# A change to a kernel

A Trainium2 kernel in raw Bass. Each change is traced through the code before it is run; then its result is given, and at the end why.

## The inputs

From the reference program:

~~~python
D_MODEL = 1024
BATCH = 1
SEQ = 512
DEPTH = 1
DEC_BATCH = 8
DEC_SEQ = 1
PAST_LEN = 4096
PAGE_SIZE = 128
D_MIX = D_MODEL
D_SSM = D_MIX // 2
D_GMLP = D_MIX - D_SSM
SSM_GROUP = 16
N_SSM_GROUPS = D_SSM // SSM_GROUP
SSM_STATE = 64
CHUNK = 128
N_GMLP_HEADS = 4
GMLP_HEAD = D_GMLP // N_GMLP_HEADS
N_EXPERT_GROUPS = 4
EXPERTS_PER_GROUP = 8
N_EXPERTS = N_EXPERT_GROUPS * EXPERTS_PER_GROUP
TOP_K_INNER = 2
D_EXPERT = D_MODEL // 2
D_IN = 2 * D_SSM + 2 * D_GMLP
EPS = 1e-6
DT_MIN = 1e-3
DT_MAX = 1e-1
kernel_name = 'hymba_s5_gmlp_hmoe_step'
~~~

The reference program's inputs, by name, type and shape:

~~~text
x_prompt: float32 [1, 512, 1024]
x_sample: float32 [8, 1, 1024]
state_ssm_re: float32 [1, 8, 32, 64]
state_ssm_im: float32 [1, 8, 32, 64]
norm1_g: float32 [1, 1024]
w_in: float32 [1, 1024, 2048]
lam_re: float32 [1, 32, 64]
lam_im: float32 [1, 32, 64]
log_dt: float32 [1, 32]
ssm_b_re: float32 [1, 32, 64, 16]
ssm_b_im: float32 [1, 32, 64, 16]
ssm_c_re: float32 [1, 32, 16, 64]
ssm_c_im: float32 [1, 32, 16, 64]
ssm_d: float32 [1, 32, 16]
gmlp_norm_g: float32 [1, 4, 128]
gmlp_w_s: float32 [1, 4, 128, 128]
gmlp_b_s: float32 [1, 4, 128]
out_norm_ssm_g: float32 [1, 512]
out_norm_gmlp_g: float32 [1, 512]
w_out: float32 [1, 1024, 1024]
norm2_g: float32 [1, 1024]
w_router_group: float32 [1, 1024, 4]
b_router_group: float32 [1, 4]
w_router_expert: float32 [1, 1024, 32]
b_router_expert: float32 [1, 32]
w_gate: float32 [1, 32, 1024, 512]
w_up: float32 [1, 32, 1024, 512]
w_down: float32 [1, 32, 512, 1024]
final_norm_g: float32 [1024]
~~~

## The kernel

This version passes the check below. Parts that the changes do not touch are left out, as marked.

~~~python
import itertools
import math
from contextlib import ExitStack
import concourse.bass as bass
from concourse import mybir
D = 1024
DS = 512
NP_, NS = 512, 8
NTOK = NP_ + NS
NT = 5
ROWS = [128, 128, 128, 128, NS]
KD = D // 128
NQ, NST = 16, 128
T = 4
NB = NP_ // T
UC = NB + 2 * NS
YC = NB + NS
NH = 4
NG, EPG, NE = 4, 8, 32
DE = 512
C = 64
NX = 2 * NTOK // C
# ... lines 23 to 33 left out
def build(nc, a, o):
    f32, i32, bf16 = mybir.dt.float32, mybir.dt.int32, mybir.dt.bfloat16
    ALU, ACT, AX = mybir.AluOpType, mybir.ActivationFunctionType, mybir.AxisListType
    ctx = ExitStack()
    with ctx:
        def sb(name, shape, dt=f32):
            return ctx.enter_context(nc.sbuf_tensor(name, shape, dt))
        def sem(name):
            return ctx.enter_context(nc.semaphore(name))
        hn2_d = nc.dram_tensor("hn2_d", (NTOK, D), f32, kind="Internal").ap()
        y2_d = nc.dram_tensor("y2_d", (2 * NTOK, D), f32, kind="Internal").ap()
# ... lines 45 to 52 left out
        def view(at, *shape):
            n = math.prod(shape)
            v = mem[:, ARENA + at:ARENA + at + n]
            names = "abcde"[:len(shape)]
            if len(shape) == 1:
                return v
            return v.rearrange(f"p ({' '.join(names)}) -> p {' '.join(names)}",
                               **dict(zip(names, shape)))
# ... lines 61 to 97 left out
        hn2T = view(8808, KD, 128)
        hn2 = view(9832, 2, D)
        x2 = view(12288, NT, D)
        gfb = view(18432, D)
        xg = view(19456, 2, D)
        xgT = view(21504, 2, KD, C)
        hT = view(22528, 2, 4, C)
        yst = cut(0, 2, D)
        gated = cut(2048, 2, DE)
# ... lines 107 to 113 stand in the diff
        g1 = tiny[:, 18:26]
        gab = tiny[:, 26:34]
        ss = tiny[:, 34:66].rearrange("p (a n) -> p a n", a=4)
        fx = tiny[:, 66:71]
        epsc = tiny[:, 71:72]
        ones = tiny[:, 72:74]
        g2 = tiny[:, 84:92]
        rab = tiny[:, 74:84].rearrange("p (t j) -> p t j", j=2)
# ... lines 122 to 137 left out
        def small(at, *shape):
            return view(23808 + at, *shape)
        def as_bf16(v):
            return v.bitcast(bf16)
# ... lines 142 to 147 left out
        tbl = small(0, NE, 2)[0:C].bitcast(i32)
# ... lines 149 to 151 left out
        igx = small(104, 2)[0:C].bitcast(i32)
        cw = small(106, 2, NT)
# ... lines 154 to 157 left out
        Wp, Wq, Wr, Wm = (small(226 + 10 * k, NT, 2) for k in range(4))
# ... lines 159 to 161 left out
        ex = small(310, NT, NG + 1)
        row_oh = as_bf16(small(376, NT * C)).rearrange("p (t j c) -> p t j c", t=NT, j=2)
        oh12 = small(696, NT, 2, NE)
        brb = small(336, 36)
        xxg = view(17408, D)
        xyst = xxg
        xhT = view(23040, 4, C)
        xxgT = view(23296, KD, C)
        xsg = view(23296, DE)
        xhh = xsg
        xprod = view(17408, 2 * NT, NE)
        xtile = view(17728, 3, 2 * NT)
        xoh = as_bf16(view(17760, NT * (NX + 1))).rearrange("p (k x) -> p k x", k=2 * NT)
        xentry = as_bf16(view(17856, 2 * NT * (NX + 1))).rearrange("p (k x w) -> p k x w", k=2 * NT, w=2)
        xrow = view(18048, 4, NE)
        vi = sb("vi", [128, C])
        iot = vi[:, :]
        ids = view(18176, 4, 2 * NE)[0:C]
        ohb = sb("ohb", [128, NT, 32], bf16)
        trib = sb("trib", [128, 128], bf16)
# ... lines 182 to 187 stand in the diff
        w_full = [sem(f"w_full{s}") for s in range(NSLOT)]
        lam_in, bc_in, c_in, h0_in, ws_in, misc_in, g1_in = map(
            sem, "lam_in bc_in c_in h0_in ws_in misc_in g1_in".split())
        st_out = sem("st_out")
        consts, zs_zero, u_zero, ws_masked, pool_step = map(
            sem, "consts zs_zero u_zero ws_masked pool_step".split())
        dve_step, act_step = sem("dve_step"), sem("act_step")
        lraw_rdy, lam_ps, small_ps, small_ev = map(
            sem, "lraw_rdy lam_ps small_ps small_ev".split())
        xsq, ms_rdy, rms_rdy, x_scaled, xT_ps, hn_copied = map(
            sem, "xsq ms_rdy rms_rdy x_scaled xT_ps hn_copied".split())
        pre_v, pre_a = sem("pre_v"), sem("pre_a")
        lp_rdy, qt_rdy, rot_rdy, ptst_rdy = map(sem, "lp_rdy qt_rdy rot_rdy ptst_rdy".split())
        xa_ps, u_copied, zp_ps, zs_copied, zT_ps, zT_used = map(
            sem, "xa_ps u_copied zp_ps zs_copied zT_ps zT_used".split())
        in_ps, in_ev = sem("in_ps"), sem("in_ev")
        pt_ps, pt_copied, m_ps, m_copied, v_ps, v_copied = map(
            sem, "pt_ps pt_copied m_ps m_copied v_ps v_copied".split())
        turned_im, h_rdy, hout_ps, hout_copied = map(
            sem, "turned_im h_rdy hout_ps hout_copied".split())
        y_ps, y_ev, ya_rdy, s_ps, yb_rdy, vbn, sq_rdy = map(
            sem, "y_ps y_ev ya_rdy s_ps yb_rdy vbn sq_rdy".split())
        gq, gr = sem("gq"), sem("gr")
        sum_ps, srow_rdy, rab_ps, rab_ms, rab_rt = map(
            sem, "sum_ps srow_rdy rab_ps rab_ms rab_rt".split())
        o_ps, o_ev, o_sc = sem("o_ps"), sem("o_ev"), sem("o_sc")
        n2sq, n2rt, hn2_rdy, rest_in, x2T_ps, x2T_ev, lg_ps, lg_ev, wr_rdy, rt_rdy = map(
            sem, "n2sq n2rt hn2_rdy rest_in x2T_ps x2T_ev lg_ps lg_ev wr_rdy rt_rdy".split())
        hn2_out = [sem(f"hn2_out{u}") for u in range(2)]
        ex_in, ex_out, oh_rdy, pre_ps, tot_ps, slot_rdy, tbl_ps, tbl_rdy = map(
            sem, "ex_in ex_out oh_rdy pre_ps tot_ps slot_rdy tbl_ps tbl_rdy".split())
        iota_rdy, vals_rdy, xslot_rdy, xtbl_ps, xtbl_rdy = map(
            sem, "iota_rdy vals_rdy xslot_rdy xtbl_ps xtbl_rdy".split())
        gu_used, gu_half, ig_rdy, is_rdy = map(sem, "gu_used gu_half ig_rdy is_rdy".split())
        xx_ig, xx_in, xx_T, xx_Tev, xx_gu, xx_sg, xx_h, xx_hT, xx_hTev, xx_dn, xx_y0, xx_y1, xx_out = map(
            sem, ("xx_ig xx_in xx_T xx_Tev xx_gu xx_sg xx_h xx_hT xx_hTev xx_dn xx_y0 xx_y1 xx_out").split())
        xg_in = [sem(f"xg_in{u}") for u in range(2)]
        y_out = [sem(f"y_out{u}") for u in range(2)]
# ... lines 226 to 232 stand in the diff
        w_gu = a["w_gu"]
# ... lines 234 to 240 stand in the diff
        def as4(s):
            return ring[:, s, :].rearrange("p (k n) -> p k n", k=4)
        def by_pair(ps):
            return ps[:, :, :].rearrange("p a (b c) -> p (a b) c", c=256)
        def x_rows(t):
            return T4[:, t, :] if t < 4 else xs4[0:NS]
# ... lines 247 to 249 left out
        def u_copy(ql, e):
            src = psB[32 * ql:32 * ql + 32, :, :].rearrange("p m (b j) -> p j m b", j=T)[:, 3 - e]
            dst = U[32 * e:32 * e + 32, :, 0:NB].rearrange("p (m l) b -> p l m b", l=4)[:, ql]
            return dst, src
        def stored(eng, n, u):
            if not isinstance(n, int) or n > 0:
                eng.wait_ge(y_out[u], n * 16)
        @block.sync
        def _(sp):
            def unit(s, src):
                sp.dma_start(src[0], src[1]).then_inc(w_full[s], 16)
# ... lines 261 to 295 left out
            sp.dma_start(o[6].rearrange("o b l n -> (o b l) n"), vbs[0:NS]).then_inc(st_out, 16)
            sp.wait_ge(hout_copied, 1)
            for j, src in enumerate((hout[0:NQ, 0, :], hout[NQ:2 * NQ, 0, :], hout[:, 1, :], hout[:, 2, :])):
                sp.dma_start(o[2 + j][0].rearrange("b (q g) s -> (b q) (g s)", g=2), src).then_inc(st_out, 16)
            sp.wait_ge(y_ps, 4)
            for t in range(NT):
                sp.dma_start(x2[0:ROWS[t], t, :], xsrc(t)).then_inc(x_in[t], 16)
            sp.wait_ge(s_ps, NH)
            sp.dma_start(g2, a["norm2_g"]).then_inc(rest_in, 16)
            sp.dma_start(gfb, a["final_norm_g"].unsqueeze(0).to_broadcast([128, D])).then_inc(rest_in, 16)
            sp.dma_start(wr, a["w_router"]).then_inc(rest_in, 16)
            sp.dma_start(brb[:, 0:NG], a["b_router_group"].to_broadcast([128, NG])).then_inc(rest_in, 16)
            sp.dma_start(brb[:, NG:], a["b_router_expert"].to_broadcast([128, NE])).then_inc(rest_in, 16)
# ... lines 309 to 311 left out
            load(0, 0)
            sp.wait_ge(st_out, 16 * 5)
            sp.wait_ge(yb_rdy, 5)
# ... lines 315 to 320 stand in the diff
            sp.wait_ge(o_ev, 4)
            load(2, 0)
            load(2, 1)
# ... lines 324 to 327 left out
            for e in range(3, 6):
                if e == 3:
                    sp.wait_ge(gu_half, 1)
                else:
                    sp.wait_ge(gu_used, e - 2)
                load(e, 0)
                sp.wait_ge(gu_used, e - 2)
                load(e, 1)
                sp.wait_ge(dn_ps, e - 2)
                load(e, 2)
            with sp.Fori(1, (NE - 5) // 3) as i:
                for g in range(3):
                    e = i * 3 + (3 + g)
                    sp.wait_ge(gu_used, i * 3 + (g + 1))
                    for j in range(2):
                        sp.dma_start(ring[:, 3 * g + j, :], w_gu[bass.ds(e * 2 + j, 1)].rearrange("e p n -> p (e n)")).then_inc(w_full[3 * g + j], 16)
                    sp.wait_ge(dn_ps, i * 3 + (g + 1))
                    sp.dma_start(ring[:, 3 * g + 2, :], w_dn[bass.ds(e, 1)].rearrange("e p n -> p (e n)")).then_inc(w_full[3 * g + 2], 16)
            for e in range(NE - 2, NE):
                sp.wait_ge(gu_used, e - 2)
                load(e, 0)
# ... lines 349 to 356 stand in the diff
                    sp.dma_start(yin[0:ROWS[t], 2 * t + c, :], y2_d[r0:r0 + ROWS[t], :]).then_inc(y_in[t], 16)
            for n, t in enumerate(LAST_ORDER):
                sp.wait_ge(f_done, n + 1)
                dst = o[0][0, t * 128:(t + 1) * 128, :] if t < 4 else o[1].rearrange("b l d -> (b l) d")
                sp.dma_start(dst, x2[0:ROWS[t], t, :]).then_inc(f_out, 16)
            sp.wait_ge(f_out, 16 * NT)
        @block.scalar
        def _(act):
            A = nc.scalar.activation
            steps = [0]
            def link(ins):
                steps[0] += 1
                ins.then_inc(act_step, 1)
                act.wait_ge(act_step, steps[0])
# ... lines 371 to 373 left out
            def root(t):
                act.wait_ge(xsq, t + 1)
                r = ROWS[t]
                A(st[0:r, 8 + t:9 + t], st[0:r, t:t + 1], ACT.Sqrt, scale=1.0 / D, bias=epsc[0:r, :]).then_inc(rms_rdy, 1)
            for t in range(NT):
                act.wait_ge(x_in[t], 16)
                A(junk[t][0:ROWS[t]], x_rows(t), ACT.Square, accum_out=st[0:ROWS[t], t:t + 1]).then_inc(xsq, 1)
# ... lines 381 to 437 left out
            for ql in range(4):
                act.wait_ge(y_ps, ql + 1)
                for i in range(T):
                    dst = mixT[32 * ql:32 * ql + 32, 0:4, 0:NP_].rearrange("p m (b i) -> p i m b", i=T)[:, i]
                    bank = 2 * (ql % 2)
                    src = by_pair(psB)[32 * i:32 * i + 32, 2 * bank:2 * bank + 4, 0:NB]
                    A(dst, src, ACT.Gelu)
                src = by_pair(psB)[0:32, 2 * bank:2 * bank + 4, NB:YC]
# ... lines 446 to 469 left out
            def normed(n, t):
                r = ROWS[t]
                act.wait_ge(rt_rdy, n + 1)
                A(hn2[0:r, n % 2, :], x2[0:r, t, :], ACT.Copy, scale=ss[0:r, 3, t:t + 1]).then_inc(hn2_rdy, 1)
                act.wait_ge(hn2_rdy, n + 1)
                act.dma_start(hn2_d[t * 128:t * 128 + r, :], hn2[0:r, n % 2, :]).then_inc(hn2_out[n % 2], 16)
            def x2T_copy(n, t):
                act.wait_ge(x2T_ps, n + 1)
                r = ROWS[t]
                ps = (psB, psA)[t % 2]
                A(hn2T[:, :, 0:r], ps[:, 0:2, :].rearrange("p a (b n) -> p (a b) n", n=128)[:, :, 0:r], ACT.Copy).then_inc(x2T_ev, 1)
# ... lines 481 to 494 left out
            x2T_copy(4, 3)
            normed(4, 3)
            act.wait_ge(ex_in, 1)
# ... lines 498 to 503 stand in the diff
                A(sg[64:128, u, :], ps[0:64, 1, :], ACT.Silu).then_inc(sg_rdy, 1)
                if before:
# ... lines 506 to 518 stand in the diff
                ps = (psA, psB)[u]
                act.wait_ge(hT_ps, s + 1)
                A(hT[:, u, :, :], ps[:, 2, 0:256].rearrange("p (k c) -> p k c", k=4), ACT.Copy).then_inc(hT_ev, 1)
                act.wait_ge(dn_ps, s + 1)
                stored(act, n_stored, u)
                A(yst[0:C, u, 0:512], ps[0:64, 3, :], ACT.Copy).then_inc(y0_ev, 1)
            tile_step(0, 0, 0, before=False, own=True)
            tile_step(1, 0, 1, before=False, own=True)
            tile_step(2, 0, 0, before=False)
# ... lines 528 to 548 stand in the diff
            V = nc.vector
            steps = [0]
            def link(ins):
                steps[0] += 1
                ins.then_inc(dve_step, 1)
                dve.wait_ge(dve_step, steps[0])
            def tt(out, x, y, op):
                return V.tensor_tensor(out, x, y, op)
# ... lines 557 to 565 left out
            def hnT_copy(t):
                dve.wait_ge(xT_ps, t + 1)
                r = ROWS[t]
                for j in range(2 if t < 4 else 1):
                    nk = 4 if t < 4 else 8
                    src = psA[:, 2 * (t % 2) + j, 0:nk * r].rearrange("p (k n) -> p k n", k=nk)
# ... lines 572 to 640 left out
            for r in range(2):
                for par in range(2):
                    src = psA[:, 2 + r, :].rearrange("p (q g h) -> p g q h", g=2, h=16)[64 * par:64 * par + 64, par]
# ... lines 644 to 668 left out
            for e, at in ((3, NB), (0, NB + NS)):
                for ql in range(4):
                    src = psA[32 * ql:32 * ql + 32, 1, 0:32].rearrange("p (m n) -> p m n", m=4)
# ... lines 672 to 750 left out
            for h in range(NH):
# ... lines 752 to 756 left out
                V.tensor_scalar(yb, ub, gab[:, 4 + h:5 + h], None, ALU.mult).then_inc(yb_rdy, 1)
            ubs = uT[:, :, NP_:NTOK]
            link(tt(ubs, vsT, ubs, ALU.mult))
            tt(mixT[:, 4:8, NP_:NTOK], ubs, gab[:, 4:8].unsqueeze(2).to_broadcast([128, NH, NS]), ALU.mult).then_inc(yb_rdy, 1)
# ... lines 761 to 763 left out
            for g in range(4):
                ins = V.tensor_copy(rab[32 * g:32 * g + NS, 4, 0:1], psA[32 * g:32 * g + NS, 1 if g < 2 else 0, 68:69])
# ... lines 766 to 769 left out
            dve.wait_ge(rest_in, 16 * 5)
            link(tt(wr, wr, g2.unsqueeze(2).to_broadcast([128, KD, 36]), ALU.mult))
            dve.wait_ge(st_out, 16 * 5)
            V.memset(LG, 0.0)
            V.memset(rs[:, :, :], 0.0)
            V.memset(m8, 0.0)
            V.memset(Wq, 0.0)
            V.memset(one32, 1.0)
            V.memset(oh12, 0.0).then_inc(wr_rdy, 1)
            dve.wait_ge(iota_rdy, 1)
            dve.wait_ge(vals_rdy, 1)
            link(V.tensor_scalar(thr, iot[:, 0:8], 1.0, float(C), ALU.add, ALU.mult))
            hi, lo = vals[:, :, :, 0], vals[:, :, :, 1]
            link(V.tensor_scalar(hi, rowid, 0.125, -0.4375, ALU.mult, ALU.add))
# ... lines 784 to 786 left out
            def root(n, t):
                r = ROWS[t]
                dve.wait_ge(n2rt, n + 1)
                V.reciprocal(ss[0:r, 3, t:t + 1], ss[0:r, 1, t:t + 1]).then_inc(rt_rdy, 1)
# ... lines 791 to 833 left out
            for n, t in enumerate(ORDER):
                ps = (psB, psA)[t % 2]
# ... lines 836 to 877 left out
            tt(ex[:, :, NG], m8[:, :, 1], m8[:, :, 0], ALU.subtract).then_inc(ex_in, 1)
# ... lines 879 to 894 left out
            link(tt(xoh, iot[:, 0:NX + 1].unsqueeze(1).to_broadcast([128, 2 * NT, NX + 1]),
                    tile.unsqueeze(2).to_broadcast([128, 2 * NT, NX + 1]), ALU.is_equal))
            tt(xentry, xoh.unsqueeze(3).to_broadcast([128, 2 * NT, NX + 1, 2]),
               vals.rearrange("p t j w -> p (t j) w").unsqueeze(2).to_broadcast([128, 2 * NT, NX + 1, 2]), ALU.mult).then_inc(xslot_rdy, 1)
            def xT_copy(s, u):
                dve.wait_ge(xgT_ps, s + 1)
                tt(xgT[:, u], (psA, psB)[u][:, 0, :].rearrange("p (k c) -> p k c", k=KD),
                   g2.unsqueeze(2).to_broadcast([128, KD, C]), ALU.mult).then_inc(xgT_ev, 1)
            def tail(s, n_stored, u):
# ... lines 904 to 909 stand in the diff
                V.tensor_tensor(hh[0:64, u, :], sg[64:128, u, :], ps[64:128, 1, :], ALU.mult).then_inc(h_done, 1)
                if not last:
                    xT_copy(s + 1, 1 - u)
                if before:
# ... lines 914 to 927 stand in the diff
            rows_of(tblx, psA[:, 3, 128:512], NX + 1).then_inc(xtbl_rdy, 1)
            xT_copy(0, 0)
            dve.wait_ge(xtbl_rdy, 1)
            dve.wait_ge(ex_out, 1)
            link(V.tensor_reduce(R(1), ex[:, :, 0:NG], AX.X, ALU.add))
            link(V.reciprocal(R(2), R(1)))
# ... lines 934 to 964 stand in the diff
            steps = [0]
            def link(ins):
                steps[0] += 1
                ins.then_inc(pool_step, 1)
                pool.wait_ge(pool_step, steps[0])
            def tt(out, x, y, op):
                return G.tensor_tensor(out, x, y, op)
            link(G.memset(ident[:, :], 0.0))
            link(G.affine_select(out=ident[:, :], in_=ident[:, :], compare_op=ALU.not_equal, fill=1.0, base=0,
# ... lines 974 to 979 left out
            G.memset(trib[:, :], 1.0).then_inc(consts, 1)
            link(G.memset(PTst, 0.0))
            link(G.memset(QT, 0.0))
            G.memset(MT, 0.0).then_inc(consts, 1)
            G.memset(U[:, :, NB:UC], 0.0).then_inc(u_zero, 1)
            pool.wait_ge(ws_in, 16)
            G.affine_select(out=Ws, in_=Ws, compare_op=ALU.is_ge, fill=0.0, base=0,
                            pattern=[[0, NH], [-1, 128]], channel_multiplier=1).then_inc(ws_masked, 1)
# ... lines 988 to 990 left out
            G.iota(iot, [[1, C]], base=0, channel_multiplier=0, allow_small_or_imprecise_dtypes=True).then_inc(iota_rdy, 1)
# ... lines 992 to 1031 left out
            for h in range(2):
# ... lines 1033 to 1035 left out
                if h:
                    pool.wait_ge(h_rdy, 1)
                link(tt(S(2), q8(VH[:, 1])[:, :, 0:NB], q8(rot[:, 0]), ALU.mult))
                link(tt(S(3), q8(VH[:, 0])[:, :, 0:NB], q8(rot[:, 1]), ALU.mult))
# ... lines 1040 to 1045 stand in the diff
            ins.then_inc(vals_rdy, 1)
            pool.wait_ge(tbl_rdy, 1)
            pool.wait_ge(hn2_out[0], 48)
            pool.wait_ge(hn2_out[1], 32)
            def gather(dst, rows_ap):
                return G.indirect_dma_start(out=dst, out_offset=None, in_=hn2_d[:, :],
                                            in_offset=bass.IndirectOffsetOnAxis(ap=rows_ap, axis=0),
                                            bounds_check=NTOK - 1, oob_is_err=False)
            def scatter(src, rows_ap):
                return G.indirect_dma_start(out=y2_d[:, :], out_offset=bass.IndirectOffsetOnAxis(ap=rows_ap, axis=0),
                                            in_=src, in_offset=None, bounds_check=2 * NTOK - 1, oob_is_err=False)
            def wait_before(signal, count):
                count = count if isinstance(count, int) else pool.to_reg(count)
                pool.wait_ge(tbl_rdy, 1)
                pool.wait_ge(signal, count)
            def fetch_first(s):
                gather(xg[0:C, s, :], tbl[:, s, 0:1]).then_inc(xg_in[s], 16)
            def fetch(s, u):
                G.tensor_copy(ig[:, u:u + 1], tbl[:, bass.ds(s, 1), 0]).then_inc(ig_rdy, 1)
                wait_before(ig_rdy, s - 1)
                gather(xg[0:C, u, :], ig[:, u:u + 1]).then_inc(xg_in[u], 16)
            def store(s, n_stored, u):
                stored(pool, n_stored, u)
                G.tensor_copy(isc[:, u:u + 1], tbl[:, bass.ds(s, 1), 1]).then_inc(is_rdy, 1)
                wait_before(y0_ev, s + 1)
                pool.wait_ge(y1_ev, s + 1)
                pool.wait_ge(is_rdy, s + 1)
                scatter(yst[0:C, u, :], isc[:, u:u + 1]).then_inc(y_out[u], 16)
            def fetch_further(x):
# ... lines 1075 to 1080 stand in the diff
                    fetch(s + 2, u)
                if before:
# ... lines 1083 to 1095 stand in the diff
                        fetch_further(x1)
                if own:
# ... lines 1098 to 1103 stand in the diff
                fetch_further(0)
            tile_step(0, 0, 0, before=False, own=True)
            tile_step(1, 0, 1, before=False, own=True)
            tile_step(2, 0, 0, before=False)
            with pool.Fori(1, NE // 2 - 2) as i:
                tile_step(i * 2 + 1, i, 1)
# ... lines 1110 to 1121 stand in the diff
                return nc.tensor.matmul(out, lhsT, rhs, start=start, stop=stop, skip_group_check=True)
            def tr(out, in_):
                p = in_.shape[0]
                b0 = in_.base_partition() if callable(in_.base_partition) else in_.base_partition
                return nc.tensor.transpose(out, in_, ident[b0:b0 + p, b0:b0 + p])
            pe.wait_ge(consts, 1)
            for t in range(NT):
                r = ROWS[t]
# ... lines 1130 to 1141 left out
            tr(psB[:, 3, 0:48], lraw).then_inc(lam_ps, 1)
# ... lines 1143 to 1257 left out
            def out_proj(n, t, part=None):
                ps = (psB, psA)[t % 2]
# ... lines 1260 to 1272 left out
            def router(n, t):
                r = ROWS[t]
                ps = (psB, psA)[t % 2]
# ... lines 1276 to 1354 left out
            def x_T(out, x):
                for k in range(KD):
                    ins = tr(out[:, C * k:C * k + C], x[:, 128 * k:128 * k + 128])
                return ins
            def gate_up(out, xT, g, n, halfway=None):
                for k in range(KD):
                    if k == 4 and halfway:
                        halfway()
                    if k % 4 == 0:
                        pe.wait_ge(w_full[3 * g + k // 4], (n + (1 + PRIOR[3 * g + k // 4])) * 16)
                    w = as8(3 * g + k // 4)
                    mm(out[0:64], xT[:, k, :], w[:, k % 4, :], k == 0, k == KD - 1)
                    ins = mm(out[64:128], xT[:, k, :], w[:, 4 + k % 4, :], k == 0, k == KD - 1)
                return ins
            def h_T(out, h):
                for k in range(4):
                    ins = tr(out[:, C * k:C * k + C], h[:, 128 * k:128 * k + 128])
                return ins
            def down(out, hT_, g, n):
                pe.wait_ge(w_full[3 * g + 2], (n + (1 + PRIOR[3 * g + 2])) * 16)
                for k in range(4):
                    for h in range(2):
                        ins = mm(out[64 * h:64 * h + 64], hT_[:, k, :], as4(3 * g + 2)[:, k, 512 * h:512 * h + 512], k == 0, k == 3)
                return ins
            def wait_before(signal, count):
# ... lines 1380 to 1385 stand in the diff
                g_before, n, n_before = (g - 1) % 3, i * 2 + j // 3, i * 2 + (j - 1) // 3
                pe.wait_ge(xgT_ev, s + 1)
                if split:
                    x0, x1 = x0_first, x1_first
                def half_used(none_left):
                    with pe.If(none_left):
                        pe.drain().then_inc(gu_half, 1)
                gate_up(ps[:, 1, :], xgT[:, u], g, n, (lambda: half_used(x0 >= x1)) if split else None).then_inc(gu_ps, 1)
                if before:
                    wait_before(h_done, s)
                    h_T(other[:, 2, :], hh[0:64, 1 - u, :]).then_inc(hT_ps, 1)
                if not last:
                    wait_before(xg_in[1 - u], (i * 3 + ((j + 1) // 2 + 1)) * 16)
                    x_T(other[:, 0, :], xg[0:C, 1 - u, :]).then_inc(xgT_ps, 1)
                if before:
                    pe.wait_ge(hT_ev, s)
                    down(other[:, 3, :], hT[:, 1 - u], g_before, n_before).then_inc(dn_ps, 1)
                if not split:
                    x0 = pe.value_load(xb[0:1, bass.ds(s, 1)], min_val=0, max_val=NX)
# ... lines 1405 to 1425 stand in the diff
                    pe.wait_ge(hT_ev, s + 1)
                    down(ps[:, 3, :], hT[:, u], g, n).then_inc(dn_ps, 1)
            further_table()
            x0_first = pe.value_load(xb[0:1, 0:1], min_val=0, max_val=NX)
# ... lines 1430 to 1436 stand in the diff
                for j in range(3, 9):
# ... lines 1438 to 1448 stand in the diff
          'b_router_expert', 'w_gu', 'w_down', 'final_norm_g']
_OUTS = [(1, NP_, D), (NS, 1, D), (1, 1, 32, 64), (1, 1, 32, 64), (1, NS, 32, 64), (1, NS, 32, 64), (1, NS, 1, DS)]
def kernel(**inputs):
    import numpy as np
# ... lines 1453 to 1473 left out
~~~

## The check

Each version is built for the chip and then run in the instruction-level simulator with its race detector on. The run must end, and the outputs must be finite and agree with the reference within bounds. A version can fail by a data race, a semaphore race, a deadlock, NaN or inf, wrong values, a read of memory that it has not written, or a refusal by the build. The simulator fills memory that was never written with NaN and refuses most reads of bytes that still belong to an earlier tile.

## Change 1, to the kernel above

~~~diff
--- before.py
+++ after.py
@@ -107,7 +107,7 @@
         sg, hh = gated, gated
         yin = ring[:, 0:3, :].rearrange("p s (c n) -> p (s c) n", n=D)
         ident = sb("ident", [128, 128])
-        tiny = sb("tiny", [128, 92])
+        tiny = sb("tiny", [128, 96])
         sel = tiny[:, 0:8]
         ldt = tiny[0:48, 8:10]
         w00 = tiny[:, 10:18].rearrange("p (h w) -> p h w", w=2)
@@ -182,6 +182,13 @@
         oneb = sb("oneb", [128, 128], bf16)
         iof = iot[:, 0:NE]
         xb = sb("xb", [1, NE + 1], i32)
+        zeros = yst[:, 0, :]
+        ylast = yst[64:128, 1, :]
+        picks = yst[64:128, 0, 0:NTOK]
+        tokens = yst[64:128, 1, 0:NTOK]
+        of_last = view(22368, 2, NT, 2)
+        cw3 = as_bf16(view(22392, NT * 2 * 2)).rearrange("p (t j w) -> p t j w", t=NT, j=2)
+        tok_cw = tiny[64:128, 92:94]
         psA = ctx.enter_context(nc.psum_tensor("psA", [128, 4, 512], f32))
         psB = ctx.enter_context(nc.psum_tensor("psB", [128, 4, 512], f32))
         x_in = [sem(f"x_in{t}") for t in range(NT)]
@@ -226,7 +233,9 @@
         xgT_ps, xgT_ev, gu_ps, sg_rdy, h_done, hT_ps, hT_ev, dn_ps, y0_ev, y1_ev = map(
             sem, "xgT_ps xgT_ev gu_ps sg_rdy h_done hT_ps hT_ev dn_ps y0_ev y1_ev".split())
         y_in = [sem(f"y_in{t}") for t in range(NT)]
-        f_scaled, f_first, f_sum, f_rt, f_done, f_out = map(sem, "f_scaled f_first f_sum f_rt f_done f_out".split())
+        zero_rdy, zero_out, tokens_rdy, cw3_rdy, cw_ps, picks_rdy, rest_out, y_last = map(
+            sem, "zero_rdy zero_out tokens_rdy cw3_rdy cw_ps picks_rdy rest_out y_last".split())
+        f_acc, f_ps, f_sum, f_sq, f_rt, f_done, f_out = map(sem, "f_acc f_ps f_sum f_sq f_rt f_done f_out".split())
         block = ctx.enter_context(nc.Block())
         w_in_q = a["w_in"][0].rearrange("(p k) n -> p k n", k=KD)
         w_out_v = a["w_out"][0].rearrange("(k p) n -> p k n", p=128)
@@ -234,7 +243,9 @@
         w_dn = a["w_down"]
         XA, GA, UB, VB = range(4)
         ORDER = (0, 1, 2, 4, 3)
-        LAST_ORDER = (4, 0, 1, 2, 3)
+        LAST_ORDER = (0, 1, 2, 4, 3)
+        LAST_PS = {0: psA[:, 0:2, :], 1: psA[:, 2:4, :], 2: psB[:, 0:2, :], 4: psB[0:NS, 2:4, :], 3: psA[:, 0:2, :]}
+        KEPT = (2, 3)
         PRIOR = [2, 2, 2] + [0] * 6
         def as8(s):
             return ring[:, s, :].rearrange("p (k n) -> p k n", k=KD)
@@ -315,6 +326,9 @@
             sp.wait_ge(sq_rdy, 9)
             for j in range(3):
                 load(1, j)
+            sp.wait_ge(zero_rdy, 1)
+            sp.dma_start(y2_d[0:1024, :].rearrange("(a p) n -> p a n", p=128), zeros.unsqueeze(1).to_broadcast([128, 8, D])).then_inc(zero_out, 16)
+            sp.dma_start(y2_d[1024:2 * NTOK, :], zeros[0:2 * NTOK - 1024]).then_inc(zero_out, 16)
             sp.wait_ge(o_ps, NT)
             load(0, 1)
             load(0, 2)
@@ -349,8 +363,9 @@
                 load(e, 1)
                 sp.wait_ge(dn_ps, e - 2)
                 load(e, 2)
-            for u in range(2):
-                sp.wait_ge(y_out[u], 16 * NE // 2)
+            sp.wait_ge(rest_out, 1)
+            sp.wait_ge(y_out[0], 16 * (NE // 2))
+            sp.wait_ge(y_out[1], 16 * (NE // 2 - 1))
             for t in LAST_ORDER:
                 for c in range(2):
                     r0 = c * NTOK + t * 128
@@ -498,6 +513,14 @@
             A(ex[:, :, :], ex[:, :, :], ACT.Exp).then_inc(ex_out, 1)
             A(fx[:, 0:1], epsc[:, :], ACT.Silu)
             act.wait_ge(xtbl_rdy, 1)
+            def further(x0, x1, other):
+                with act.If(x0 < x1), act.Fori(x0, x1) as x:
+                    act.wait_ge(xx_gu, x + 1)
+                    A(xsg[64:128], other[0:64, 1, :], ACT.Silu).then_inc(xx_sg, 1)
+                    act.wait_ge(xx_hT, x + 1)
+                    A(xhT, other[:, 2, 0:256].rearrange("p (k c) -> p k c", k=4), ACT.Copy).then_inc(xx_hTev, 1)
+                    act.wait_ge(xx_dn, x + 1)
+                    A(xyst[0:C, 0:512], other[0:64, 0, :], ACT.Copy).then_inc(xx_y0, 1)
             def tile_step(s, i, u, last=False, before=True, own=False):
                 ps, other = (psA, psB)[u], (psA, psB)[1 - u]
                 act.wait_ge(gu_ps, s + 1)
@@ -506,13 +529,7 @@
                     tail(s - 1, i, 1 - u)
                 x0 = act.value_load(xb[0:1, bass.ds(s, 1)], min_val=0, max_val=NX)
                 x1 = act.value_load(xb[0:1, bass.ds(s + 1, 1)], min_val=0, max_val=NX)
-                with act.If(x0 < x1), act.Fori(x0, x1) as x:
-                    act.wait_ge(xx_gu, x + 1)
-                    A(xsg[64:128], other[0:64, 1, :], ACT.Silu).then_inc(xx_sg, 1)
-                    act.wait_ge(xx_hT, x + 1)
-                    A(xhT, other[:, 2, 0:256].rearrange("p (k c) -> p k c", k=4), ACT.Copy).then_inc(xx_hTev, 1)
-                    act.wait_ge(xx_dn, x + 1)
-                    A(xyst[0:C, 0:512], other[0:64, 0, :], ACT.Copy).then_inc(xx_y0, 1)
+                further(x0, x1, other)
                 if own:
                     tail(s, i, u)
             def tail(s, n_stored, u):
@@ -528,21 +545,28 @@
             with act.Fori(1, NE // 2 - 1) as i:
                 tile_step(i * 2 + 1, i, 1)
                 tile_step(i * 2 + 2, i, 0)
-            tile_step(NE - 1, NE // 2 - 1, 1)
-            tail(NE - 1, NE // 2 - 1, 1)
-            def scale_first(t):
-                r = ROWS[t]
-                act.wait_ge(y_in[t], 32)
-                A(yin[0:r, 2 * t, :], yin[0:r, 2 * t, :], ACT.Copy, scale=cw[0:r, 0, t:t + 1]).then_inc(f_scaled, 1)
+            tail(NE - 2, NE // 2 - 1, 0)
+            x0 = act.value_load(xb[0:1, NE - 1:NE], min_val=0, max_val=NX)
+            x1 = act.value_load(xb[0:1, NE:NE + 1], min_val=0, max_val=NX)
+            further(x0, x1, psA)
+            act.wait_ge(gu_ps, NE)
+            A(sg[64:128, 1, :], psB[0:64, 1, :], ACT.Silu).then_inc(sg_rdy, 1)
             A(fx[:, 0:1], epsc[:, :], ACT.Sqrt)
-            scale_first(LAST_ORDER[0])
-            scale_first(LAST_ORDER[1])
+            act.wait_ge(hT_ps, NE)
+            A(hT[:, 1, :, :], psB[:, 2, 0:256].rearrange("p (k c) -> p k c", k=4), ACT.Copy).then_inc(hT_ev, 1)
+            act.wait_ge(dn_ps, NE)
+            act.wait_ge(picks_rdy, 1)
+            A(ylast[:, 0:512], psB[0:64, 3, :], ACT.Copy).then_inc(y_last, 1)
             for n, t in enumerate(LAST_ORDER):
-                if n + 2 < NT:
-                    scale_first(LAST_ORDER[n + 2])
-                r = ROWS[t]
-                act.wait_ge(f_sum, n + 1)
-                link(A(yin[0:r, 2 * t, :], x2[0:r, t, :], ACT.Square, accum_out=fx[0:r, t:t + 1]))
+                r = ROWS[t]
+                if t in KEPT:
+                    act.wait_ge(f_ps, n + 1)
+                    src = LAST_PS[t].rearrange("p a n -> p (a n)")
+                else:
+                    act.wait_ge(f_sum, n + 1 if t < 2 else 3)
+                    src = x2[0:r, t, :]
+                A(yin[0:r, 2 * t, :], src, ACT.Square, accum_out=fx[0:r, t:t + 1]).then_inc(f_sq, 1)
+                act.wait_ge(f_sq, n + 1)
                 A(ss[0:r, 2, t:t + 1], fx[0:r, t:t + 1], ACT.Sqrt, scale=1.0 / D, bias=epsc[0:r, :]).then_inc(f_rt, 1)
         @block.vector
         def _(dve):
@@ -904,6 +928,15 @@
                 dve.wait_ge(dn_ps, s + 1)
                 stored(dve, n_stored, u)
                 V.tensor_copy(yst[0:C, u, 512:1024], (psA, psB)[u][64:128, 3, :]).then_inc(y1_ev, 1)
+            def further(x0, x1, ps, other):
+                with dve.If(x0 < x1), dve.Fori(x0, x1) as x:
+                    dve.wait_ge(xx_T, x + 1)
+                    tt(xxgT, ps[:, 0, :].rearrange("p (k c) -> p k c", k=KD),
+                       g2.unsqueeze(2).to_broadcast([128, KD, C]), ALU.mult).then_inc(xx_Tev, 1)
+                    dve.wait_ge(xx_sg, x + 1)
+                    V.tensor_tensor(xhh[0:64], xsg[64:128], other[64:128, 1, :], ALU.mult).then_inc(xx_h, 1)
+                    dve.wait_ge(xx_dn, x + 1)
+                    V.tensor_copy(xyst[0:C, 512:1024], other[64:128, 0, :]).then_inc(xx_y1, 1)
             def tile_step(s, i, u, last=False, before=True, own=False):
                 ps, other = (psA, psB)[u], (psA, psB)[1 - u]
                 dve.wait_ge(sg_rdy, s + 1)
@@ -914,14 +947,7 @@
                     tail(s - 1, i, 1 - u)
                 x0 = dve.value_load(xb[0:1, bass.ds(s, 1)], min_val=0, max_val=NX)
                 x1 = dve.value_load(xb[0:1, bass.ds(s + 1, 1)], min_val=0, max_val=NX)
-                with dve.If(x0 < x1), dve.Fori(x0, x1) as x:
-                    dve.wait_ge(xx_T, x + 1)
-                    tt(xxgT, ps[:, 0, :].rearrange("p (k c) -> p k c", k=KD),
-                       g2.unsqueeze(2).to_broadcast([128, KD, C]), ALU.mult).then_inc(xx_Tev, 1)
-                    dve.wait_ge(xx_sg, x + 1)
-                    V.tensor_tensor(xhh[0:64], xsg[64:128], other[64:128, 1, :], ALU.mult).then_inc(xx_h, 1)
-                    dve.wait_ge(xx_dn, x + 1)
-                    V.tensor_copy(xyst[0:C, 512:1024], other[64:128, 0, :]).then_inc(xx_y1, 1)
+                further(x0, x1, ps, other)
                 if own:
                     tail(s, i, u)
             dve.wait_ge(xtbl_ps, 1)
@@ -934,31 +960,68 @@
             link(V.tensor_scalar(R(3), ex[:, :, NG], 1.0, None, ALU.add))
             link(V.reciprocal(R(3), R(3)))
             link(tt(cw[:, 0, :], R(3), R(2), ALU.mult))
-            tt(cw[:, 1, :], cw[:, 0, :], ex[:, :, NG], ALU.mult)
+            link(tt(cw[:, 1, :], cw[:, 0, :], ex[:, :, NG], ALU.mult))
+            left, part = of_last[:, 0], of_last[:, 1]
+            link(tt(left, oh12[:, :, :, NE - 1], cw.rearrange("p j t -> p t j"), ALU.mult))
+            for k in range(3):
+                link(V.tensor_copy(cw3[:, :, :, k], left))
+                if k < 2:
+                    link(V.tensor_copy(part, cw3[:, :, :, k]))
+                    link(tt(left, left, part, ALU.subtract))
+            V.memset(cw3[:, :, :, 3], 0.0).then_inc(cw3_rdy, 1)
+            dve.wait_ge(zero_out, 32)
+            dve.wait_ge(tokens_rdy, 1)
+            dve.wait_ge(cw_ps, 1)
+            V.tensor_copy(tok_cw[:, 0:1], tbl[:, NE - 1, 0:1])
+            link(V.tensor_reduce(tok_cw[:, 1:2], psB[0:C, 3, 0:3], AX.X, ALU.add))
+            V.tensor_scalar(picks, tokens, tok_cw[:, 0:1], tok_cw[:, 1:2], ALU.is_equal, ALU.mult).then_inc(picks_rdy, 1)
             tile_step(0, 0, 0, before=False, own=True)
             tile_step(1, 0, 1, before=False, own=True)
             tile_step(2, 0, 0, before=False)
             with dve.Fori(1, NE // 2 - 1) as i:
                 tile_step(i * 2 + 1, i, 1)
                 tile_step(i * 2 + 2, i, 0)
-            tile_step(NE - 1, NE // 2 - 1, 1, last=True)
-            tail(NE - 1, NE // 2 - 1, 1)
-            def add_second(n):
-                t = LAST_ORDER[n]
+            tail(NE - 2, NE // 2 - 1, 0)
+            x0 = dve.value_load(xb[0:1, NE - 1:NE], min_val=0, max_val=NX)
+            x1 = dve.value_load(xb[0:1, NE:NE + 1], min_val=0, max_val=NX)
+            further(x0, x1, psB, psA)
+            dve.wait_ge(sg_rdy, NE)
+            V.tensor_tensor(hh[0:64, 1, :], sg[64:128, 1, :], psB[64:128, 1, :], ALU.mult).then_inc(h_done, 1)
+            def add_rows(t):
                 r = ROWS[t]
                 dve.wait_ge(y_in[t], 32)
-                dve.wait_ge(f_first, n + 1)
-                V.scalar_tensor_tensor(x2[0:r, t, :], yin[0:r, 2 * t + 1, :], cw[0:r, 1, t:t + 1], x2[0:r, t, :],
-                                       ALU.mult, ALU.add).then_inc(f_sum, 1)
-            add_second(0)
-            for n, t in enumerate(LAST_ORDER):
-                if n + 1 < NT:
-                    add_second(n + 1)
+                for j in range(2):
+                    ins = V.scalar_tensor_tensor(x2[0:r, t, :], yin[0:r, 2 * t + j, :], cw[0:r, j, t:t + 1], x2[0:r, t, :],
+                                                 ALU.mult, ALU.add)
+                    if j == 0:
+                        link(ins)
+                ins.then_inc(f_acc, 1)
+            def add_last(n, t):
+                dve.wait_ge(f_ps, n + 1)
+                dve.wait_ge(f_acc, n + 1)
+                x2t = x2[0:ROWS[t], t, :].rearrange("p (a n) -> p a n", a=2)
+                tt(x2t, x2t, LAST_PS[t], ALU.add).then_inc(f_sum, 1)
+            def scaled(n, t):
                 r = ROWS[t]
                 dve.wait_ge(f_rt, n + 1)
                 link(V.reciprocal(ss[0:r, 3, t:t + 1], ss[0:r, 2, t:t + 1]))
-                V.scalar_tensor_tensor(x2[0:r, t, :], x2[0:r, t, :], ss[0:r, 3, t:t + 1], gfb[0:r],
-                                       ALU.mult, ALU.mult).then_inc(f_done, 1)
+                src = LAST_PS[t].rearrange("p a n -> p (a n)") if t in KEPT else x2[0:r, t, :]
+                V.scalar_tensor_tensor(x2[0:r, t, :], src, ss[0:r, 3, t:t + 1], gfb[0:r], ALU.mult, ALU.mult).then_inc(f_done, 1)
+            add_rows(0)
+            add_rows(1)
+            dve.wait_ge(dn_ps, NE)
+            V.tensor_copy(ylast[:, 512:1024], psB[64:128, 3, :]).then_inc(y_last, 1)
+            add_rows(2)
+            add_last(0, 0)
+            add_rows(4)
+            add_last(1, 1)
+            add_rows(3)
+            scaled(0, 0)
+            scaled(1, 1)
+            scaled(2, 2)
+            add_last(3, 4)
+            scaled(3, 4)
+            scaled(4, 3)
         @block.gpsimd
         def _(pool):
             G = nc.gpsimd
@@ -1040,6 +1103,10 @@
                 tt(S(2), S(2), S(3), ALU.subtract).then_inc(turned_im, 1)
             pool.wait_ge(h_rdy, 2)
             pool.wait_ge(s_ps, NH)
+            pool.wait_ge(yb_rdy, 5)
+            pool.wait_ge(hout_copied, 1)
+            G.memset(zeros, 0.0).then_inc(zero_rdy, 1)
+            G.iota(tokens, [[1, NTOK]], base=0, channel_multiplier=0, allow_small_or_imprecise_dtypes=True).then_inc(tokens_rdy, 1)
             for j in range(2):
                 ins = G.iota(rowid[:, :, j], [[128, NT]], base=j * NTOK + 1, channel_multiplier=1,
                              allow_small_or_imprecise_dtypes=True)
@@ -1075,6 +1142,14 @@
                 G.tensor_copy(igx[:, :], tblx[:, bass.ds(x, 1), :].rearrange("c t w -> c (t w)")).then_inc(xx_ig, 1)
                 wait_before(xx_ig, x + 1)
                 gather(xxg[0:C, :], igx[:, 0:1]).then_inc(xx_in, 16)
+            def further(x0, x1):
+                with pool.If(x0 < x1), pool.Fori(x0, x1) as x:
+                    wait_before(xx_y0, x + 1)
+                    pool.wait_ge(xx_y1, x + 1)
+                    scatter(xyst[0:C, :], igx[:, 1:2]).then_inc(xx_out, 16)
+                    wait_before(xx_out, (x + 1) * 16)
+                    with pool.If(x + 1 < x1):
+                        fetch_further(x + 1)
             def tile_step(s, i, u, last=False, before=True, own=False, ahead=True):
                 if ahead:
                     pool.wait_ge(xgT_ps, s + 1)
@@ -1083,13 +1158,7 @@
                     store(s - 1, i, 1 - u)
                 x0 = pool.value_load(xb[0:1, bass.ds(s, 1)], min_val=0, max_val=NX)
                 x1 = pool.value_load(xb[0:1, bass.ds(s + 1, 1)], min_val=0, max_val=NX)
-                with pool.If(x0 < x1), pool.Fori(x0, x1) as x:
-                    wait_before(xx_y0, x + 1)
-                    pool.wait_ge(xx_y1, x + 1)
-                    scatter(xyst[0:C, :], igx[:, 1:2]).then_inc(xx_out, 16)
-                    wait_before(xx_out, (x + 1) * 16)
-                    with pool.If(x + 1 < x1):
-                        fetch_further(x + 1)
+                further(x0, x1)
                 if not last:
                     x_next = pool.value_load(xb[0:1, bass.ds(s + 2, 1)], min_val=0, max_val=NX)
                     with pool.If(x1 < x_next):
@@ -1098,6 +1167,7 @@
                     store(s, i, u)
             fetch_first(0)
             fetch_first(1)
+            pool.wait_ge(zero_out, 32)
             pool.wait_ge(xtbl_rdy, 1)
             x_first = pool.value_load(xb[0:1, 1:2], min_val=0, max_val=NX)
             with pool.If(x_first > 0):
@@ -1110,12 +1180,11 @@
                 tile_step(i * 2 + 2, i, 0)
             tile_step(NE - 3, NE // 2 - 2, 1)
             tile_step(NE - 2, NE // 2 - 2, 0, ahead=False)
-            tile_step(NE - 1, NE // 2 - 1, 1, last=True, ahead=False)
-            store(NE - 1, NE // 2 - 1, 1)
-            for n, t in enumerate(LAST_ORDER):
-                r = ROWS[t]
-                pool.wait_ge(f_scaled, n + 1)
-                tt(x2[0:r, t, :], x2[0:r, t, :], yin[0:r, 2 * t, :], ALU.add).then_inc(f_first, 1)
+            store(NE - 2, NE // 2 - 1, 0)
+            x0 = pool.value_load(xb[0:1, NE - 1:NE], min_val=0, max_val=NX)
+            x1 = pool.value_load(xb[0:1, NE:NE + 1], min_val=0, max_val=NX)
+            further(x0, x1)
+            G.memset(igx[:, 0:1], 0).then_inc(rest_out, 1)
         @block.tensor
         def _(pe):
             def mm(out, lhsT, rhs, start, stop):
@@ -1380,6 +1449,22 @@
                 count = count if isinstance(count, int) else pe.to_reg(count)
                 pe.wait_ge(slot_rdy, 1)
                 pe.wait_ge(signal, count)
+            def further(x0, x1, ps, other, g, n, n_xT, half_used=None, release=True):
+                with pe.If(x0 < x1), pe.Fori(x0, x1) as x:
+                    wait_before(xx_in, (x + 1) * 16)
+                    x_T(ps[:, 0, :], xxg[0:C]).then_inc(xx_T, 1)
+                    pe.wait_ge(xx_Tev, x + 1)
+                    gate_up(other[:, 1, :], xxgT, g, n, (lambda: half_used(x + 1 >= x1)) if half_used else None).then_inc(xx_gu, 1)
+                    if release:
+                        with pe.If(x + 1 >= x1):
+                            pe.drain().then_inc(gu_used, 1)
+                    wait_before(xx_h, x + 1)
+                    h_T(other[:, 2, :], xhh[0:64]).then_inc(xx_hT, 1)
+                    pe.wait_ge(xx_hTev, x + 1)
+                    pe.wait_ge(xgT_ev, n_xT)
+                    down(other[:, 0, :], xhT, g, n).then_inc(xx_dn, 1)
+                    pe.wait_ge(xx_y0, x + 1)
+                    pe.wait_ge(xx_y1, x + 1)
             def tile_step(i, j, last=False, before=True, own=False, split=False):
                 s, u, g = i * 6 + j, j % 2, j % 3
                 ps, other = (psA, psB)[u], (psA, psB)[1 - u]
@@ -1405,21 +1490,7 @@
                     x1 = pe.value_load(xb[0:1, bass.ds(s + 1, 1)], min_val=0, max_val=NX)
                 with pe.If(x0 >= x1):
                     pe.drain().then_inc(gu_used, 1)
-                with pe.If(x0 < x1), pe.Fori(x0, x1) as x:
-                    wait_before(xx_in, (x + 1) * 16)
-                    x_T(ps[:, 0, :], xxg[0:C]).then_inc(xx_T, 1)
-                    pe.wait_ge(xx_Tev, x + 1)
-                    gate_up(other[:, 1, :], xxgT, g, n, (lambda: half_used(x + 1 >= x1)) if split else None).then_inc(xx_gu, 1)
-                    with pe.If(x + 1 >= x1):
-                        pe.drain().then_inc(gu_used, 1)
-                    wait_before(xx_h, x + 1)
-                    h_T(other[:, 2, :], xhh[0:64]).then_inc(xx_hT, 1)
-                    pe.wait_ge(xx_hTev, x + 1)
-                    if not last:
-                        pe.wait_ge(xgT_ev, s + 2)
-                    down(other[:, 0, :], xhT, g, n).then_inc(xx_dn, 1)
-                    pe.wait_ge(xx_y0, x + 1)
-                    pe.wait_ge(xx_y1, x + 1)
+                further(x0, x1, ps, other, g, n, s + 2 if not last else s + 1, half_used if split else None)
                 if own:
                     wait_before(h_done, s + 1)
                     h_T(ps[:, 2, :], hh[0:64, u, :]).then_inc(hT_ps, 1)
@@ -1430,7 +1501,13 @@
             x1_first = pe.value_load(xb[0:1, 1:2], min_val=0, max_val=NX)
             pe.wait_ge(xg_in[0], 16)
             x_T(psA[:, 0, :], xg[0:C, 0, :]).then_inc(xgT_ps, 1)
+            pe.wait_ge(cw3_rdy, 1)
+            for n, (t, j) in enumerate(itertools.product(range(NT), range(2))):
+                r = ROWS[t]
+                ins = mm(psB[0:C, 3, 0:4], row_oh[0:r, t, j, :], cw3[0:r, t, j, :], n == 0, n == 2 * NT - 1)
+            ins.then_inc(cw_ps, 1)
             tile_step(0, 0, before=False, own=True, split=True)
+            pe.wait_ge(picks_rdy, 1)
             tile_step(0, 1, before=False, own=True)
             tile_step(0, 2, before=False)
             with pe.Fori(0, 4) as i:
@@ -1438,11 +1515,34 @@
                     tile_step(i, j)
             for j in range(3, 7):
                 tile_step(4, j)
-            tile_step(4, 7, last=True)
+            pe.wait_ge(h_done, NE - 1)
+            h_T(psA[:, 2, :], hh[0:64, 0, :]).then_inc(hT_ps, 1)
+            pe.wait_ge(hT_ev, NE - 1)
+            down(psA[:, 3, :], hT[:, 0], (NE - 2) % 3, (NE - 2) // 3).then_inc(dn_ps, 1)
+            x0 = pe.value_load(xb[0:1, NE - 1:NE], min_val=0, max_val=NX)
+            x1 = pe.value_load(xb[0:1, NE:NE + 1], min_val=0, max_val=NX)
+            pe.wait_ge(xgT_ev, NE)
+            g, n = (NE - 1) % 3, (NE - 1) // 3
+            further(x0, x1, psB, psA, g, n, NE, release=False)
+            gate_up(psB[:, 1, :], xgT[:, 1], g, n).then_inc(gu_ps, 1)
             pe.wait_ge(h_done, NE)
             h_T(psB[:, 2, :], hh[0:64, 1, :]).then_inc(hT_ps, 1)
             pe.wait_ge(hT_ev, NE)
-            down(psB[:, 3, :], hT[:, 1], (NE - 1) % 3, (NE - 1) // 3).then_inc(dn_ps, 1)
+            down(psB[:, 3, :], hT[:, 1], g, n).then_inc(dn_ps, 1)
+            pe.wait_ge(y_last, 2)
+            pe.wait_ge(y0_ev, NE - 1)
+            pe.wait_ge(y1_ev, NE - 1)
+            for n, t in enumerate(LAST_ORDER):
+                if t in KEPT:
+                    pe.wait_ge(f_acc, n + 1)
+                    if t == 3:
+                        pe.wait_ge(f_sum, 1)
+                for h in range(2):
+                    out = LAST_PS[t][:, h, :]
+                    if t in KEPT:
+                        mm(out, ident[:, :], x2[:, t, 512 * h:512 * h + 512], True, False)
+                    ins = mm(out, picks[:, 128 * t:128 * t + ROWS[t]], ylast[:, 512 * h:512 * h + 512], t not in KEPT, True)
+                ins.then_inc(f_ps, 1)
 _NAMES = ['x_prompt', 'x_sample', 'state_ssm_re', 'state_ssm_im', 'norm1_g', 'w_in', 'lam_re', 'lam_im', 'log_dt',
           'ssm_b_re', 'ssm_b_im', 'ssm_c_re', 'ssm_c_im', 'ssm_d', 'gmlp_norm_g', 'gmlp_w_s', 'gmlp_b_s',
           'out_norm_ssm_g', 'out_norm_gmlp_g', 'w_out', 'norm2_g', 'w_router', 'b_router_group',
~~~

### Trace

1. Hunks in order.
- `tiny` grows to 96 columns; `tok_cw` is columns 92:94, partitions 64:128.
- New views: `zeros`, `ylast`, `picks`, `tokens` inside `yst`; `of_last` at 22368 (20 words), `cw3` at 22392 (20 words).
- New semaphores: `zero_*`, `tokens_rdy`, `cw3_rdy`, `cw_ps`, `picks_rdy`, `rest_out`, `y_last`, `f_acc`, `f_ps`, `f_sq`.
- `LAST_ORDER`, `LAST_PS`, `KEPT`.
- SP: two DMAs zero `y2_d` from `zeros`; the final wait becomes `rest_out` plus `y_out` 256 and 240.
- ACT, DVE, Pool, PE: `further` is factored out; expert 31 stays on chip in `ylast`.
- DVE: `cw3`, `tok_cw`, `picks`; new final sums.
- Pool: memset of `zeros`, iota of `tokens`.
- PE: ten matmuls into `psB[0:C, 3, 0:4]`; final matmuls into `LAST_PS`.

2. Does `zeros` overlap `picks`? `zeros = yst[:, 0, :]` covers 128 partitions; `picks` is its partitions 64:128, columns 0:520. DVE writes `picks` after `dve.wait_ge(zero_out, 32)`, the full count of both DMAs. The expert tails write `yst[0:C]` after `dn_ps`. DVE's tails follow its own wait. ACT's first tail, `tail(0)`, follows `hT_ps` 1, which needs `h_done` 1 from DVE, issued after DVE's `zero_out` wait. Pool's scatters follow `pool.wait_ge(zero_out, 32)`. All three writers come behind the zeroing.

3. Does the memset hit live bytes? `cut` is left out, so what earlier shares `cut(0, 2, D)` cannot be listed. The memset stands behind `h_rdy` 2, `s_ps` NH, `yb_rdy` 5 and `hout_copied` 1. It does not stand behind `sq_rdy` 9 or `o_ps`; whether those cover these bytes is in omitted lines.

4. SP's `zero_rdy` wait: Pool needs `yb_rdy` 5 and `hout_copied` 1, both already awaited by SP above. No cycle. Rows 0:1024 as 8×128 plus 16 rows make 1040 = 2·NTOK.

5. Space for `of_last` and `cw3`: 22368..22388 and 22392..22412. `xgT = view(21504, 2, KD, C)` holds 2·8·64 = 1024 words, 21504..22528. So both views lie inside `xgT[:, 1]` (22016..22528), offsets 352..396, the k=5 and k=6 chunks, on all partitions. `xgT[:, 1]` is written by `xT_copy(1, 1)` within DVE's `tile_step(0)`. Readers before it: DVE reads `left` and `part` under `link`; PE reads `cw3` until `cw_ps`. DVE passes `dve.wait_ge(cw_ps, 1)` before `tile_step(0)`, so the overwrite comes after the last matmul read. Earlier content there: `xT_copy(0, 0)` writes only 21504..22016; `small` starts at 23808. Other earlier tenants are omitted.

6. Writers of `cw3`: three `tensor_copy` under `link`, then the memset of column 3 raises `cw3_rdy`. All four columns, 128 partitions are written. `oh12` was memset whole; `cw` comes from `ex` on all partitions. The matmuls read only `0:r` rows. `row_oh` and `cw3` are both bf16. `row_oh` is ready before `tbl_rdy`, and PE passed `xg_in[0]`, whose gather follows `pool.wait_ge(tbl_rdy, 1)`.

7. `psB` bank 3, quadrants 0–1: one group, `start` on n == 0. DVE reads it after `cw_ps`. The next writer is `down(psB[:, 3])` for expert 1 in PE's `tile_step(0, 1)`, behind the new `pe.wait_ge(picks_rdy, 1)`, which follows the linked reduce. In `tile_step(0, 0)` `other` is `psB`, used at banks 0, 1, 2 only. No collision.

8. The `tok_cw` chain. `V.tensor_copy(tok_cw[:, 0:1], tbl[:, NE - 1, 0:1])` carries no semaphore. The next instruction, the reduce, is linked, and the `tensor_scalar` waits on `dve_step`. The Trainium skill, VectorE: DVE Perf Modes, says a same-engine read after write is stale without a semaphore but that one intervening DVE op removes it; here both an intervening op and a wait on it exist. Both writes move partitions 0:64 to 64:128, as the passing `yst[0:C, u, 512:1024]` copy from `[64:128]` moves in the other direction; each has a single tensor input. In the `tensor_scalar`, `tokens`, both pointer scalars (both f32) and `picks` all start at 64. `tbl` readiness for DVE: `cw_ps` follows `xg_in[0]`, which follows `tbl_rdy`. Empty slots get weight 0, since `row_oh` is zero there for the tokens of expert 31 and `cw3` is zero for the others.

9. `tokens` against `ylast`: the same bytes. `tokens` is read by the `tensor_scalar`; ACT writes `ylast[:, 0:512]` after `picks_rdy`; DVE writes 512:1024 after many later linked ops and `dn_ps` 32. `ylast` is on partitions 64:128, the scatter of expert 29 reads 0:64: disjoint.

10. Loop counts. DVE and ACT loops end at s = 30 (i = 14), `tail(29)` inside; `tail(30, 15, 0)` waits `y_out[0]` 240 for experts 0..28. DVE's step 30 runs `xT_copy(31, 1)`, giving `xgT_ev` 32, which PE awaits. Pool: stores 0..30, so `y_out[0]` = 16·16 = 256 and `y_out[1]` = 15·16 = 240, the SP constants. PE: j = 3..6 at i = 4 gives s = 27..30; then `hT_ps` 31, `dn_ps` 31, then 32 for both. g = 1, n = 10 matches i·2 + j//3 = 8 + 2.

11. `further` moved ahead of expert 31's own gate. `x_T(psB[:, 0])` follows `xgT_ev` 32. `gate_up(psA[:, 1])` follows `h_done` 31. `h_T(psA[:, 2])` follows `hT_ev` 31. ACT and DVE run `tail(30)` on bank 3 first, then `further`. `gu_used` is awaited by SP only up to 29, so `release=False` blocks nothing. `gate_up(psB[:, 1])` last reader was `h_done` 30. `sg[64:128, 1]` likewise. `down(psB[:, 3])`: `tail(29)` precedes `h_done` 32 on DVE and `hT_ev` 31 on ACT in queue order, which the PSUM page gives as strict FIFO for those queues. `rest_out` follows the loop's `xx_out` wait.

12. `yin` overlays ring slots 0..2 plus; `2*t + c` up to 9 within `ring[:, 0:3]`. Slots 0–2 serve expert 30, whose `down` precedes `y_out[0]` 256. Expert 31 uses slots 3–5, untouched. Its further tiles use g = 1 too.

13. Final PSUM. PE waits `y_last` 2, `y0_ev` 31, `y1_ev` 31, freeing all banks. Tile 3 reuses `psA[0:2]` after `f_sum` 1, tile 0's read. `f_acc` order 0, 1, 2, 4, 3 gives 3 for tile 2, 4 for tile 4, 5 for tile 3, matching n + 1. `f_sum` 3 is tile 4. ACT reads KEPT banks, then `f_rt`, then DVE reads them. The identity matmul (K = 128) and the `picks` matmul (rows 64:128) write one bank. The PSUM page warns of different row tiles of one tiling mode; these are a full array and a 64-row tile overlapping in rows. ACT's junk write to `yin[2t]` follows `f_acc` through `f_sum` or `f_ps`. DVE order: `scaled(2,2)` needs `f_rt` 3, not `f_sum` 3; no cycle.

14. Values: unstored rows of expert 31 read as zero; `picks` carries the weight as long as expert 31 has at most 64 tokens. No certain fault was found. The riskiest accesses are the `zeros` memset over unseen tenants, closed as far as printed by its four waits, and the unlinked `tok_cw` copy, closed by the linked reduce. A pass is the forecast, a data race the next likeliest.

Verdict before the run: it passes the check (chance of passing: 62 in 100).

### Result

The version failed with a data race.

~~~text
RaceCondition: Serialization hazard (Pool instruction with Q7 core 4 writing SBUF partitions 64-79 then Pool instruction with Q7 core 0 writing SBUF partitions 64-79): the earlier instruction is Pool instruction #111 and engine Pool is only synchronized with Pool instructions through #110 when the current instruction issues; two Q7 cores both reading, or both writing, the same 16 SBUF partitions at the same time can corrupt data and hang the Pool engine (seen on trn2 hardware). Make the Pool engine wait for the earlier instruction's completion before it issues the current one.
Earlier instruction:
I-2175 :  PL Memset wait:S[hout_copied]>=1 out=[dt.float32@front_c_set:[[3072, 128], [1, 1024]]] mode=Const constant=0  update:S[zero_rdy]++1
Current instruction:
I-2176 :  PL Iota out=[dt.float32@front_c_set+197632:[[3072, 64], [1, 520]]] pattern=[[1, 520]] base=0 channel_multiplier=0  update:S[tokens_rdy]++1
~~~

## Trying a fix

The message names two Pool instructions in a row. #111 is `G.memset(zeros, 0.0)`, which starts at partition 0, so its Q7 core 4 writes partitions 64-79. The iota into `tokens` starts at partition 64, so its core 0 writes the same 64-79; the offset 197632 is 64 * 3072 + 1024. Their columns are disjoint, but the hazard goes by core and partitions. Pool is synchronized only through #110, because the memset raises `zero_rdy` and Pool never waits for it. Both lines are new in change 1. The same slip follows at once: the first `rowid` iota, over 128 partitions from partition 0, has core 4 on 64-79 while core 0 may still be writing `tokens`. A repair can hold Pool for each completion. Waits on `zero_rdy` and `tokens_rdy` use signals already raised; reordering the memset and the iotas among themselves would still leave `tokens` next to a full-partition instruction.

~~~diff
--- before.py
+++ after.py
@@ -1107,5 +1107,7 @@
             pool.wait_ge(hout_copied, 1)
             G.memset(zeros, 0.0).then_inc(zero_rdy, 1)
+            pool.wait_ge(zero_rdy, 1)
             G.iota(tokens, [[1, NTOK]], base=0, channel_multiplier=0, allow_small_or_imprecise_dtypes=True).then_inc(tokens_rdy, 1)
+            pool.wait_ge(tokens_rdy, 1)
             for j in range(2):
                 ins = G.iota(rowid[:, :, j], [[128, NT]], base=j * NTOK + 1, channel_multiplier=1,
~~~

Each wait follows the one instruction that raises its semaphore to 1, so both core shifts are separated and no cycle can form; no count changes for SP or DVE. The later printed Pool compute instructions on `ig`, `isc` and `igx` appear to start at partition 0. What remains is a fault hidden behind this stop: an unseen tenant under `tokens`, or the long new tail with its reused banks. Those counts hold on recounting, so a pass is more likely than not. Chance of passing: 72 in 100.

The patched version passed the check.

The run confirms that the two waits clear the message and that nothing later in the check fails; the patched version was not run on a chip. It cures the reported pair by ordering. The `tokens_rdy` wait was not tested alone. "over 128 partitions from partition 0" rests on the left-out definition of `rowid`, so the second hazard is likely rather than shown.

## Why change 1 failed

The deciding rule is that two Q7 cores must not both write, or both read, the same 16 partitions at once. It comes from the message, which reports corruption and Pool hangs on trn2. The Trainium skill, GPSIMD Engine Reference, states that consecutive Pool instructions are no barrier between cores. Before the change neither instruction existed, so no operand starting at partition 64 stood between the `S(2)` step and the `rowid` iotas.

The trace in hindsight. No step set the two new Pool instructions against each other. Step 1 listed "Pool: memset of `zeros`, iota of `tokens`". Step 3 asked only "Does the memset hit live bytes?" and tested earlier tenants. Step 9 tested `tokens` only against `ylast`. Step 14 then called the memset "closed as far as printed by its four waits"; those waits order what precedes it, nothing that follows it on Pool.

The unchecked assumption was that neighbours on the Pool queue with disjoint bytes need no wait. The printed code showed the mismatch of start partitions in the definitions of `zeros` and `tokens`, while some other printed Pool memsets, such as `link(G.memset(PTst, 0.0))`, are linked.

The counts in steps 4, 5 and 10 hold on recounting. Step 11 named `h_done` 30 as the last read of `psB[:, 1]`; a further tile of expert 30 reads that bank later, but PE awaits `xx_h` in that loop, so no fault follows from it. Step 9 spoke of "many later linked ops" on DVE before the write of `ylast[:, 512:1024]`; the printed code has two, in `add_rows(0)` and `add_rows(1)`. The order holds all the same, since `dn_ps` 32 comes after PE's wait on `picks_rdy`.

To carry over. When a change adds a GpSimd compute instruction, compare its operands' start partitions with those of the Pool instructions before and after it that may still be running. Where different starts put two different Q7 cores on the same 16 partitions, both writing or both reading, Pool must wait for the earlier instruction's completion before it issues the later one, even where the columns are disjoint.
